# A change to a kernel

A Trainium2 kernel in Tile. Each change is traced through the code before it is run; then its result is given, and at the end why.

## The inputs

From the reference program:

~~~python
D_MODEL = 1024
BATCH = 1
SEQ = 1024
DEPTH = 1
GRID_W = 64
HEAD_DIM_A = 128
N_Q_HEADS_A = 8
N_KV_HEADS_A = 2
ROPE_THETA = 10000.0
Q_BLOCK = 128
HEAD_DIM_B = 64
N_HEADS_PER_DIL = 4
DIL_PAIRS = ((128, 1), (512, 4), (2048, 16))
N_HEADS_B = N_HEADS_PER_DIL * len(DIL_PAIRS)
BAND_BLOCK = 64
N_REL_BUCKETS = 32
REL_MAX_DIST = 1024
D_FF = 4 * D_MODEL
D_PLE = 256
NORM_EPS = 1e-6
NEG_INF = -1e30
SPLIT_SIZES = (
    N_Q_HEADS_A * HEAD_DIM_A,
    N_KV_HEADS_A * HEAD_DIM_A,
    N_KV_HEADS_A * HEAD_DIM_A,
    N_HEADS_B * HEAD_DIM_B,
    N_HEADS_B * HEAD_DIM_B,
    N_HEADS_B * HEAD_DIM_B,
    D_MODEL,
    D_MODEL,
)
D_IN_PROJ = sum(SPLIT_SIZES)
kernel_name = "hybrid_gqa_axialrope_dilated_swa_sqrelu_ple"
_drawn_inputs = setup_inputs
def setup_inputs(seed: int = 0) -> dict:
    key = jax.random.key(seed)
    ks = jax.random.split(key, 20)
    f32 = jnp.float32
    def w(k, shape, fan_in):
        return jax.random.normal(k, shape, f32) * (fan_in ** -0.5)
    def gain(k, shape):
        return 1.0 + 0.05 * jax.random.normal(k, shape, f32)
    return {
        "x": jax.random.normal(ks[0], (BATCH, SEQ, D_MODEL), f32),
        "p": jax.random.normal(ks[1], (DEPTH, BATCH, SEQ, D_PLE), f32),
        "norm_mix_g": gain(ks[2], (DEPTH, D_MODEL)),
        "w_in": w(ks[3], (DEPTH, D_MODEL, D_IN_PROJ), D_MODEL),
        "b_gate": 0.02 * jax.random.normal(ks[4], (DEPTH, 2 * D_MODEL), f32),
        "q_norm_g": gain(ks[5], (DEPTH, HEAD_DIM_A)),
        "k_norm_g": gain(ks[6], (DEPTH, HEAD_DIM_A)),
        "rel_bias": 0.5 * jax.random.normal(ks[7], (N_REL_BUCKETS, N_HEADS_B), f32),
        "w_out_a": w(ks[8], (DEPTH, N_Q_HEADS_A * HEAD_DIM_A, D_MODEL), N_Q_HEADS_A * HEAD_DIM_A),
        "w_out_b": w(ks[9], (DEPTH, N_HEADS_PER_DIL * HEAD_DIM_B, D_MODEL), N_HEADS_PER_DIL * HEAD_DIM_B),
        "w_out": w(ks[10], (DEPTH, D_MODEL, D_MODEL), D_MODEL),
        "norm_mlp_g": gain(ks[11], (DEPTH, D_MODEL)),
        "w_ff1": w(ks[12], (DEPTH, D_MODEL, D_FF), D_MODEL),
        "w_ff2": w(ks[13], (DEPTH, D_FF, D_MODEL), D_FF),
        "norm_ple_g": gain(ks[14], (DEPTH, D_MODEL)),
        "w_ple_gate": w(ks[15], (DEPTH, D_MODEL, D_MODEL), D_MODEL),
        "w_ple": w(ks[16], (DEPTH, D_PLE, D_MODEL), D_PLE),
        "final_norm_g": gain(ks[17], (D_MODEL,)),
    }
def setup_inputs(seed=0):
    import zlib
    import numpy as np
    out = dict(_drawn_inputs(seed))
    spreads = {}
    factors = {'norm_mix_g': 8.0,
     'b_gate': 8.0,
     'q_norm_g': 8.0,
     'k_norm_g': 8.0,
     'norm_ple_g': 200.0,
     'norm_mlp_g': 6.028,
     'p': 3.615,
     'w_ple_gate': 5.135,
     'w_ple': 3.623}
    for name, (base, spread) in spreads.items():
        noise = np.random.default_rng([zlib.crc32(name.encode()), seed]).standard_normal(out[name].shape)
        drawn = base * np.exp(spread * noise) if base else spread * noise
        out[name] = __import__('jax').numpy.asarray(drawn.astype(out[name].dtype))
    for name, factor in factors.items():
        out[name] = (out[name] * factor).astype(out[name].dtype)
    return out
~~~

## The kernel

This version passes the check below. Parts that the changes do not touch are left out, as marked.

~~~python
import math
from contextlib import ExitStack
import numpy as np
import concourse.bass as bass
import concourse.tile as tile
from concourse import mybir
from concourse.masks import make_identity
F32 = mybir.dt.float32
F32R = mybir.dt.float32r
I32 = mybir.dt.int32
AF = mybir.ActivationFunctionType
ALU = mybir.AluOpType
AX = mybir.AxisListType
P = 128
S = 1024
D = 1024
NT = S // P
KD = D // P
GRID_W = 64
HA, HKV, DA = 8, 2, 128
# ... lines 21 to 24 left out
FF = 4096
DPLE = 256
EPS = 1e-6
# ... lines 28 to 31 left out
C_QA, C_KA, C_VA = 0, 1024, 1280
C_QB, C_KB, C_VB = 1536, 2304, 3072
C_GA = 3840
# ... lines 35 to 40 stand in the diff
    n = np.abs(rel)
    max_exact = nb // 2
    large = max_exact + (np.log(np.maximum(n, 1) / max_exact)
                         / math.log(REL_MAX_DIST / max_exact)
                         * (nb - max_exact)).astype(np.int32)
    large = np.minimum(large, nb - 1)
    return ret + np.where(n < max_exact, n, large).astype(np.int32)
def shape_constants():
    inv = np.power(np.float32(ROPE_THETA), -np.arange(0, 64, 2, dtype=np.float32) / np.float32(64))
    tok = np.arange(S)
    cos = np.zeros((S, 2, 2, 32), np.float32)
    sin = np.zeros((S, 2, 2, 32), np.float32)
    for half, pos in enumerate((tok // GRID_W, tok % GRID_W)):
# ... lines 54 to 64 left out
class Ring:
    def __init__(self, slots):
        self.slots, self.i = list(slots), 0
    def next(self):
        s = self.slots[self.i % len(self.slots)]
        self.i += 1
        return s
class Region:
    def __init__(self, tc, name, dtype, side, space=None):
        kw = {"space": space} if space is not None else {"side": side}
        self.pool = tc.alloc_tile_pool(name=name, bufs=1, **kw)
        self.name, self.dtype, self.n = name, dtype, 0
    def take(self, n):
        self.n += 1
        t = self.pool.tile([P, n], self.dtype, name=f"{self.name}{self.n}")
        return t[:, :]
    def ring(self, k, n):
        return Ring([self.take(n) for _ in range(k)])
    def close(self):
        self.pool.release()
def v3(ap, k):
    return ap.rearrange("p (k c) -> p k c", k=k)
class Winograd:
    SIDE = {1: "a11", 2: "a12", 3: "s4", 4: "a22", 5: "s1", 6: "s2", 7: "s3"}
    def __init__(self, layer, units, ps, outs, sums, operand, a22_units=1):
        self.l, self.nc, self.a22_units = layer, layer.nc, a22_units
        self.units, self.ps, self.outs, self.sums, self.operand = units, ps, outs, sums, operand
    def half(self, n):
# ... lines 93 to 95 left out
        return tuple(v3(self.units.next(), 8) for _ in range(2))
# ... lines 97 to 101 left out
        for i, src in enumerate((x, y)):
            self.l.split(*self.cut(o, i), src)
        return self.cut(o, 0), self.cut(o, 1)
    def early(self, j, w):
        raw = v3(self.l.raw2.next(), KD)
# ... lines 107 to 114 left out
        own = self.half(1024)
# ... lines 116 to 124 left out
        ps = self.ps.next()
# ... lines 126 to 128 left out
    def pair(self, j, ops, finish, dil=1):
        return Pair(self, j, ops, finish, dil)
    def run(self, jobs, cur=None):
        jobs = list(jobs)
        for i, (j, w, finish, dil) in enumerate(jobs):
            if cur is None:
                cur = self.early(j, w)
            p = self.pair(j, cur[2], finish, dil)
            if i == 0:
                self.late(*cur)
            p.mm(1, 2)
            cur = self.early(*jobs[i + 1][:2]) if i + 1 < len(jobs) else None
            p.mm(6, 5)
            p.first()
            if cur:
                self.late(*cur)
            p.mm(7, 3, 4)
            p.second()
class Pair:
    def __init__(self, wino, j, ops, finish, dil):
        self.w, self.nc, self.j, self.o, self.p, self.finish, self.dil = wino, wino.nc, j, ops, {}, finish, dil
# ... lines 150 to 156 left out
    def add(self, out, a, i, op=ALU.add):
# ... lines 158 to 170 left out
class Layer:
    def __init__(self, tc, io, scratch):
        self.tc, self.nc, self.io, self.dr = tc, tc.nc, io, scratch
    def load(self, out, in_):
        self.nc.sync.dma_start(out, in_)
    def split(self, hi, lo, src, eng=None):
        self.nc.scalar.activation(hi, src, AF.Copy)
        (eng or self.nc.vector).tensor_tensor(out=lo, in0=src, in1=hi.bitcast(F32), op=ALU.subtract)
# ... lines 179 to 187 left out
    def rsqrt(self, y, x, t):
        v = self.nc.vector
        v.tensor_scalar(y.bitcast(I32), x.bitcast(I32), 1, None, op0=ALU.logical_shift_right)
        v.tensor_scalar(y.bitcast(I32), y.bitcast(I32), -1, 0x5F3759DF, op0=ALU.mult, op1=ALU.add)
        for _ in range(3):
            v.tensor_tensor(out=t, in0=y, in1=y, op=ALU.mult)
            v.scalar_tensor_tensor(t, t, -0.5, x, op0=ALU.mult, op1=ALU.mult)
            v.scalar_tensor_tensor(y, t, 1.5, y, op0=ALU.add, op1=ALU.mult)
    def row_rstd(self, x, junk):
        sm = self.small.next()
        ss, xe, y, t = (sm[:, i:i + 1] for i in range(4))
# ... lines 199 to 202 left out
    def norm_tile(self, x, gain, xs, ps, hi, lo, junk=None):
        nc = self.nc
        r = self.row_rstd(x, xs if junk is None else junk)
        nc.vector.scalar_tensor_tensor(xs, x, r, gain, op0=ALU.mult, op1=ALU.mult)
# ... lines 207 to 210 left out
        self.load(out, bass.AP(tensor=g.tensor, offset=g.offset, ap=[[0, P], [1, g.shape[0]]]))
    def w_chunk(self, w, c0, ring, kd=KD, cols=P):
        raw = v3(self.raw.next(), kd)
        self.load(raw, w[:, c0:c0 + cols].rearrange("(k p) c -> p k c", p=P))
        hi, lo = v3(ring.next(), kd), v3(ring.next(), kd)
        self.split(hi, lo, raw)
        return hi, lo
    def w_rows(self, w, r0, c0, cols, ring, eng=None):
        n = 1024 // cols
        raw = v3(self.raw.next(), n)
        self.load(raw, w[r0 * P:(r0 + n) * P, c0:c0 + cols].rearrange("(k p) c -> p k c", p=P))
        hi, lo = v3(ring.next(), n), v3(ring.next(), n)
# ... lines 223 to 229 left out
    def run(self):
        tc, nc, io = self.tc, self.nc, self.io
        base = Region(tc, "base", F32, "left")
        self.ident = base.take(128)
# ... lines 234 to 236 left out
        self.rq = base.take(64)
        self.qss = base.take(64)
        self.qtmp = base.take(64)
        raw = base.take(4096)
        self.raw = Ring([raw[:, 1024 * i:1024 * i + 1024] for i in range(4)])
        self.raw2 = Ring([raw[:, 2048 * i:2048 * i + 2048] for i in range(2)])
        self.gain = base.ring(1, 1024)
        self.g_ring = Ring([base.take(1024), self.gain.slots[0]])
        pad = Region(tc, "pad", F32, "right")
        pad.take(8)
        psum = Region(tc, "psum", F32, None, space=bass.MemoryType.PSUM)
        self.psum = psum.take(4096)
# ... lines 249 to 255 stand in the diff
        pad.close()
        psum.close()
        base.close()
    def mix_inputs(self):
        tc, nc, io = self.tc, self.nc, self.io
        rh = Region(tc, "rh", F32R, "right")
        hT = [v3(rh.take(8192), KD) for _ in range(2)]
        wt = rh.ring(N_WT, 1024)
        w_in = io["w_in"][0]
        ps_v, ps_t = Ring(self.bank[:4]), Ring(self.bank2[2:])
        fw = Region(tc, "fw", F32, "left")
        fx = fw.take(5 * 1024)
        slots = [fx[:, 1024 * i:1024 * i + 1024] for i in range(5)]
# ... lines 269 to 278 left out
        def weights_b(i):
            wb.extend(self.w_rows(w_in, 4 * i, C_VB + 512, 256, w_ring))
        def v_mm(y, w):
            ps = ps_v.next()[:, :512 if w is wa else 256]
            sl = slice(y * P, (y + 1) * P)
# ... lines 284 to 286 left out
        def v_out(ps, y, w):
            sl = slice(y * P, (y + 1) * P)
            n = 512 if w is wa else 256
            st = vst.next()[:, :n]
# ... lines 291 to 312 left out
        xs, rs = {}, {}
        def fetch(t):
            xs[t] = x_ring.next()
            self.load(xs[t], io["x"][0, t * P:(t + 1) * P, :])
        def rstd(ts):
            sm = self.small.next()
            ss, xe, y, tt = (sm[:, 2 * i:2 * i + 2] for i in range(4))
# ... lines 320 to 326 left out
        def norm(t):
            sl = slice(t * P, (t + 1) * P)
# ... lines 329 to 334 left out
        def differences(t):
            f0, f1 = xs[t], xs[t + 4]
            b11, b21, b12, b22 = (y[:, o:o + 512] for y in (f0, f1) for o in (0, 512))
            sl = slice(t * P, (t + 1) * P)
# ... lines 339 to 388 left out
        own = [slots[4]]
# ... lines 390 to 396 left out
        wv.close()
        fz = Region(tc, "fz", F32, "left")
        own.append(fz.take(1024))
        wi.run(jobs, cur)
        fz.close()
        ht.close()
# ... lines 403 to 417 stand in the diff
        self.s_ring, self.pt_ring = fb.ring(6, 512), fb.ring(6, 512)
        def gate_half(c, h):
            if h == 0:
                self.gw = self.w_chunk(w_in, C_GA + c * P, wt)
                self.gst = self.g_ring.next()
            w, st, ps = self.gw, self.gst, self.bank[h if c == 2 * N_GW else 0]
            hs = slice(h * 512, h * 512 + 512)
            for k in range(KD):
                self.mm3([ps], (w[0][:, k, :], w[1][:, k, :]), [(hT[0][:, k, hs], hT[1][:, k, hs])],
                         k == 0, k == KD - 1)
# ... lines 428 to 436 left out
        def operands(g, pair):
            qT, kT, vv = q_ring.next(), k_ring.next(), v_ring.next()
            self.load_qk(g, pair, qT, kT)
# ... lines 440 to 442 left out
            return qT, kT, v3(vv, 9)
        steps = [(g, pair, m) for g in range(3) for pair in range(2) for m in range(4 if g < 2 else 2)]
        got = {(0, 0): operands(0, 0)}
        fill = gates()
# ... lines 447 to 453 stand in the diff
                if step:
                    g, pair, m = step
                    if m == 0 and (g, pair) != (2, 1):
# ... lines 457 to 465 left out
                sc_ = new if step else None
                if n in (9, 17, 21):
                    self.store_nd((9, 17, 21).index(n))
# ... lines 469 to 491 stand in the diff
        tab = tmp[0:64, 3 * NOFF:3 * NOFF + P]
        nc.vector.memset(tab, 0.0)
        nc.gpsimd.dma_start(hot, io["bucket_hot"].rearrange("p (g n) -> p g n", g=3))
        nc.gpsimd.dma_start(tab[0:N_REL_BUCKETS, 0:12], io["rel_bias"])
        nc.vector.memset(tab[32:33, 0:12], -BIG)
        for g in range(3):
            pb = ps.next()[:, :NOFF]
            nc.tensor.matmul(pb, lhsT=tab, rhs=hot[:, g, :], start=True, stop=True)
            o = st[:, NOFF * (g % 2):NOFF * (g % 2) + NOFF]
            nc.vector.tensor_scalar(o, pb, -1.0, None, op0=ALU.mult)
# ... lines 502 to 529 left out
    def load_v(self, g, pair, vv):
        nc = self.nc
        src = self.dr["vb"][g][:, pair * P:(pair + 1) * P]
# ... lines 533 to 551 left out
    def scores_b(self, step, qT, kT, vv):
# ... lines 553 to 556 left out
        ps = self.ps_sc.next()
        for j, (i, w0, _) in enumerate(tiles):
# ... lines 559 to 563 left out
        for j, (i, _, _) in enumerate(tiles):
            lo = 64 if g == 0 and i == 0 else 0
            hi = 192 if g == 0 and i == NT - 1 else nk
# ... lines 567 to 579 left out
    def turn_b(self, step, p, vv):
        nc = self.nc
        pts = []
        for hh in range(2):
            pp, pt = self.ps_pt.next(), self.pt_ring.next()
# ... lines 585 to 595 left out
        for j, (_, _, vt) in enumerate(tiles):
# ... lines 597 to 620 left out
    def weights_b(self, mix):
# ... lines 622 to 628 left out
        mx, z, tt = (mix[:, 288 + 32 * i:320 + 32 * i].rearrange("p (t h) -> p t h", t=NT) for i in range(3))
# ... lines 630 to 634 left out
        v.tensor_tensor(out=z, in0=e[:, 0], in1=den[:, 0], op=ALU.mult)
        for g in (1, 2):
            v.tensor_tensor(out=tt, in0=e[:, g], in1=den[:, g], op=ALU.mult)
            v.tensor_tensor(out=z, in0=z, in1=tt, op=ALU.add)
        v.reciprocal(z, z)
        for g in range(3):
            v.tensor_tensor(out=e[:, g], in0=e[:, g], in1=z, op=ALU.mult)
        pw = self.ps_w[0:96, 0:P]
        nc.tensor.transpose(pw, w, self.ident)
# ... lines 644 to 653 stand in the diff
                for hh in range(2):
                    self.load(w[64 * hh:64 * hh + 64, :],
                              bass.AP(tensor=wd.tensor, offset=wd.offset + (HG * g + 2 * pair + hh) * S,
                                      ap=[[0, 64], [1, S]]))
                v.tensor_tensor(out=u, in0=u, in1=w, op=ALU.mult)
                if g:
                    v.tensor_tensor(out=acc, in0=acc, in1=u, op=ALU.add)
# ... lines 661 to 667 stand in the diff
        self.gain_row(own, g)
# ... lines 669 to 677 stand in the diff
        ph = v3(ps, n)
        v.tensor_tensor(out=v3(t1[:, :w], n), in0=ph, in1=cos.unsqueeze(1).to_broadcast([P, n, DA]), op=ALU.mult)
        for part in range(2):
            o, i = part * 32, (1 - part) * 32
            for hf in range(2):
                a, b = hf * 64 + o, hf * 64 + i
# ... lines 684 to 711 stand in the diff
                self.rope(ps[:, :n * P], n, tc_[:, t, :], ts_[:, t, :], t1, t2)
                if blk == 0:
                    xe, y, tt = sm[:, 2:4], sm[:, 4:6], sm[:, 6:8]
                    nc.vector.tensor_scalar(xe, sm[:, 0:2], 1.0 / DA, EPS, op0=ALU.mult, op1=ALU.add)
                    self.rsqrt(y, xe, tt)
# ... lines 717 to 736 stand in the diff
        self.oA = [v3(self.ro.take(8192), HA) for _ in range(2)]
# ... lines 738 to 758 stand in the diff
            ps = s_ps.next()
            self.mm3([ps[:, 0:512], ps[:, 512:1024]], (q[0][:, sl], q[1][:, sl]),
                     [tuple(self.kT[i][:, kv, c * 512:(c + 1) * 512] for i in range(2)) for c in range(2)],
# ... lines 762 to 768 stand in the diff
            return p
        def weights(u, probs, kc, o):
            pp = t_ps.next()
            for j in range(4):
                nc.tensor.transpose(pp[:, j * P:(j + 1) * P], probs[j][:, kc * P:(kc + 1) * P], self.ident)
            pt = pt_ring.next()
            pt = (pt[:, 0:512], pt[:, 512:1024])
            self.split(pt[0], pt[1], pp)
            return u, pt, kc, o
        def values(u, pt, kc, o):
            kv = u // 2 // (HA // HKV)
            self.mm3([o], tuple(self.vA[i][:, kc, kv * P:(kv + 1) * P] for i in range(2)), [pt],
                     kc == 0, kc == NT - 1)
        def finish(u, o):
            h, half = divmod(u, 2)
            ou, rb = ou_ring.next(), rb_ring.next()
            nc.scalar.activation(ou, o, AF.Copy)
            rden = dens[u][:, 4:8]
            nc.vector.reciprocal(rden, dens[u][:, 0:4])
            for j in range(4):
                self.load(self.dr["rd"][u, j], rden[:, j:j + 1])
            rd = self.dr["rd"][u]
            self.load(rb, bass.AP(tensor=rd.tensor, offset=rd.offset, ap=[[0, P], [1, 512]]))
            nc.vector.tensor_tensor(out=ou, in0=ou, in1=rb, op=ALU.mult)
            hs = slice(half * 512, half * 512 + 512)
            self.split(self.oA[0][:, h, hs], self.oA[1][:, h, hs], ou)
# ... lines 795 to 797 left out
        def flush():
            while late:
                args = late.pop(0)
                values(*args)
                if args[2] == NT - 1:
                    finish(args[0], args[3])
        for u in range(nu + 1):
            nxt = []
            if u < nu:
                dens[u] = den_ring.next()
# ... lines 808 to 813 stand in the diff
                    new = [weights(u - 1, probs, kc, o) for kc in (2 * j, 2 * j + 1)]
                    flush()
                    late += new
            probs = nxt
# ... lines 818 to 824 stand in the diff
            ob = self.raw.next()
            self.load(ob, self.dr["ob"][pair])
            self.split(self.oB[0][:, pair, :], self.oB[1][:, pair, :], ob)
    def mix_outputs(self):
        tc, nc, io = self.tc, self.nc, self.io
        rm, rwt, wo0 = (Region(tc, n, d, "left") for n, d in (("m", F32), ("rwt", F32R), ("wo", F32R)))
        self.left = [rm, rwt, wo0]
        m = v3(rm.take(8192), KD)
        wt = rwt.ring(8, 1024)
        wo = [(wo0.take(1024), wo0.take(1024)) for _ in range(4)]
# ... lines 835 to 837 left out
        for c in range(KD):
            wa = self.w_chunk(io["w_out_a"][0], c * P, wt)
            raw = v3(self.raw.next()[:, :256], 2)
# ... lines 841 to 855 left out
            nc.vector.tensor_tensor(out=ga, in0=ga, in1=ya, op=ALU.mult)
            nc.vector.tensor_tensor(out=gb, in0=gb, in1=yb, op=ALU.mult)
            nc.vector.tensor_tensor(out=m[:, c, :], in0=ga, in1=gb, op=ALU.add)
        fg.close()
        self.ro.close()
        self.rc = Region(tc, "rc", F32R, "right")
# ... lines 862 to 868 stand in the diff
        gm = self.gain.next()
        self.gain_row(gm, io["norm_mlp_g"][0])
        for k in range(KD):
            if k >= 4:
                s = self.wc.next()
                wo.append((s[:, :1024], s[:, 1024:]))
            raw = self.raw.next()
            self.load(raw, io["w_out"][0][k * P:(k + 1) * P, :])
            self.split(wo[k][0], wo[k][1], raw)
        ps_m, ps_t = Ring(self.bank2[:2]), Ring(self.bank2[2:])
        def scale(t, x, xs):
            r = self.row_rstd(x, xs)
            nc.vector.scalar_tensor_tensor(xs, x, r, gm, op0=ALU.mult, op1=ALU.mult)
        def turn(t, xs):
            sl = slice(t % 4 * P, t % 4 * P + P)
            ps = ps_t.next()
            for k in range(KD):
                nc.tensor.transpose(ps[:, k * P:(k + 1) * P], xs[:, k * P:(k + 1) * P], self.ident)
            for i in range(2):
                nc.scalar.activation(hf[2 * i + t // 4][:, :, sl], v3(ps[:, 512 * i:512 * i + 512], 4), AF.Copy)
        for t in range(NT):
            sl = slice(t * P, (t + 1) * P)
            x, xs = x_ring.next(), x_ring.next()
# ... lines 892 to 908 left out
        for region in self.left[::-1]:
            region.close()
    def up(self):
        tc, nc, io = self.tc, self.nc, self.io
        w1 = io["w_ff1"][0]
        left = []
        def pair_tile(name, n):
            region = Region(tc, name, F32R, "left")
            left.append(region)
            return [tuple(v3(region.take(2048), 4) for _ in range(2)) for _ in range(n)]
        b11, b21 = pair_tile("ha", 2)
        b22, t1 = pair_tile("hb", 2)
        t2, t3, t4 = pair_tile("hc", 3)
        f11, f12, f21, f22 = (v3(a, 4) for a in self.hf)
        tiles = [a[:, o:o + 1024] for a in (self.hf[i] for i in (0, 3, 1, 2)) for o in (0, 1024)]
        s_hf, s_own = tiles[6:], [self.g_ring.slots[0], self.rs]
        def presplit():
# ... lines 926 to 932 stand in the diff
                    self.load(raw, src[:, o:o + 512])
                    self.split(hi, raw.bitcast(F32R), raw)
# ... lines 935 to 954 stand in the diff
        n_pair = FF // 256
        wi = Winograd(self, Ring([x[:, o:o + 1024] for x in self.wc.slots for o in (0, 1024)]), Ring(self.bank),
                      Ring(tiles[:6]), lambda j: s_hf if j and j % 2 == 0 else s_own,
                      {1: b11, 2: b21, 3: b22, 4: t4, 5: t1, 6: t2, 7: t3}, a22_units=2)
        self.split(*b11, f11)
        self.split(*b21, f21)
# ... lines 961 to 963 left out
        self.split(*t1, f11)
        x1 = wi.early(*job(1)[:2])
# ... lines 966 to 972 left out
        a, b = wi.pair(0, x0[2], relu2), wi.pair(1, x1[2], relu2)
# ... lines 974 to 978 left out
        wi.late(*x1)
        a.mm(7, 3, 4)
        a.second()
        cur = wi.early(*job(2)[:2])
# ... lines 983 to 988 stand in the diff
        tc, nc, io = self.tc, self.nc, self.io
        w2 = io["w_ff2"][0]
        v, g = nc.vector, nc.gpsimd
# ... lines 992 to 998 stand in the diff
        x = self.x = st
        def fetch(b):
            t = [v3(raw.next(), 2) for _ in range(4)]
            r0 = 4 * b
            for i in range(2):
                self.load(t[i], self.dr["u"][r0 + 2 * i:r0 + 2 * i + 2].rearrange("c p t -> p c t"))
                self.load(t[2 + i], w2[(r0 + 2 * i) * P:(r0 + 2 * i + 2) * P, :].rearrange("(c p) d -> p c d", p=P))
            return t
        def plan(b, t):
            a11, a12, a21, a22 = (t[i][:, :, 512 * j:512 * j + 512] for j in range(2) for i in range(2))
            b11, b12, b21, b22 = (t[2 + i][:, :, 512 * j:512 * j + 512] for i in range(2) for j in range(2))
            s1, s2, s3, s4, t1, t2, t3, t4 = (v3(a, 2) for a in st)
            h = g if b else v
            g.tensor_tensor(out=s1, in0=a21, in1=a22, op=ALU.add)
            h.tensor_tensor(out=t1, in0=b12, in1=b11, op=ALU.subtract)
            g.tensor_tensor(out=s2, in0=s1, in1=a11, op=ALU.subtract)
            h.tensor_tensor(out=t2, in0=b22, in1=t1, op=ALU.subtract)
            g.tensor_tensor(out=s4, in0=a12, in1=s2, op=ALU.subtract)
            g.tensor_tensor(out=s3, in0=a11, in1=a21, op=ALU.subtract)
            h.tensor_tensor(out=t3, in0=b22, in1=b12, op=ALU.subtract)
            h.tensor_tensor(out=t4, in0=t2, in1=b21, op=ALU.subtract)
            return [(0, a11, b11), (1, a12, b21), (4, s1, t1), (5, s2, t2), (2, s4, b22), (6, s3, t3), (3, a22, t4)]
        def cut(src, eng=None):
            d = self.wc.next()
            hi, lo = v3(d[:, :1024], 2), v3(d[:, 1024:], 2)
            self.split(hi, lo, src, eng)
            return hi, lo
        def product(i, a, b, first):
            ca, cb = cut(a), cut(b)
            for h in range(2):
                ps = ps_r.next()
                for q in range(2):
                    sl = slice((2 * h + q) * P, (2 * h + q + 1) * P)
                    for k in range(2):
                        self.mm3([ps[:, q * 512:(q + 1) * 512]], (ca[0][:, k, sl], ca[1][:, k, sl]),
                                 [(cb[0][:, k, :], cb[1][:, k, :])], k == 0, k == 1)
                o = acc[i][:, h * 1024:(h + 1) * 1024]
                if first:
# ... lines 1037 to 1045 stand in the diff
            for i, a in enumerate(halves(home)):
                nc.gpsimd.dma_start(a, src[i])
            return halves(home)
        def fetch_u(home, n, i):
            nc.gpsimd.dma_start(v3(home, 2), self.dr["us"][2 * n:2 * n + 2, i].rearrange("c p t -> p c t"))
            return v3(home, 2)
        def fetch_x(*rows):
            for r in rows:
# ... lines 1054 to 1070 stand in the diff
        self.gain_row(gp, io["norm_ple_g"][0])
        wg = [fetch_hl(wc[1], wgs[0])]
        fetch_x(7)
        wg += [fetch_hl(wc[2 + i], wgs[1 + i]) for i in range(2)]
        def gather(t, c, add, sub=()):
            p = slice(t % 4 * 512, t % 4 * 512 + 512)
            o = x[t][:, 512 * c:512 * c + 512]
            for i in add:
                v.tensor_tensor(out=o, in0=o, in1=acc[i][:, p], op=ALU.add)
# ... lines 1080 to 1091 left out
        def row(r):
            sl = slice(r * P, (r + 1) * P)
# ... lines 1094 to 1099 left out
        ple = Ple(self, gp, wg, wc[4:], pa, [self.raw.slots[i] for i in (0, 1, 2)], self.raw.slots[3])
        with tc.manual_schedule(engines={mybir.EngineType.PE}):
# ... lines 1102 to 1105 left out
            fa.close()
            rg = Region(tc, "rg", F32R, "left")
            rg_ = [rg.take(2048) for _ in range(7)]
            for r in range(4, NT):
                if r == 4:
                    wg += [fetch_hl(rg_[i], wgs[3 + i]) for i in range(5)]
                    ple.wp = [fetch_hl(rg_[5 + i], self.dr["wps"][i]) for i in range(2)]
                row(r)
# ... lines 1114 to 1125 stand in the diff
        self.l, self.nc, self.gain, self.wg = layer, layer.nc, gain, wg
# ... lines 1127 to 1133 stand in the diff
        l.load(pr, l.io["p"][0, 0, t * P:(t + 1) * P, :])
# ... lines 1135 to 1169 stand in the diff
            for k in range(KD):
                l.mm3([pg], (hi[:, k, :], lo[:, k, :]), [tuple(w[:, cs] for w in self.wg[k])], k == 0, k == KD - 1)
            nc.scalar.activation(s[:, cs], pg, AF.Sigmoid)
            for k in range(2):
                l.mm3([pp], (pT[0][:, k, :], pT[1][:, k, :]), [tuple(w[:, cs] for w in self.wp[k])], k == 0, k == 1)
# ... lines 1175 to 1180 stand in the diff
        l.rsqrt(r, xe, tt)
        for c in range(2):
            cs = slice(c * 512, c * 512 + 512)
            v.scalar_tensor_tensor(y[:, cs], s[:, cs], r, self.gf[:, cs], op0=ALU.mult, op1=ALU.mult)
            l.load(l.io["out"][0][t * P:(t + 1) * P, cs], y[:, cs])
_INS = ["x", "p", "norm_mix_g", "w_in", "b_gate", "q_norm_g", "k_norm_g", "rel_bias",
        "w_out_a", "w_out_b", "w_out", "norm_mlp_g", "w_ff1", "w_ff2",
        "norm_ple_g", "w_ple_gate", "w_ple", "final_norm_g"]
def build(nc, shapes):
    io = {}
    for name, (shape, dt) in shapes.items():
        io[name[3:]] = nc.dram_tensor(name, shape, dt, kind="ExternalInput").ap()
    io["out"] = nc.dram_tensor("out_0_dram", (1, S, D), F32, kind="ExternalOutput").ap()
    scratch = {}
# ... lines 1195 to 1201 stand in the diff
        Layer(tc, io, scratch).run()
def kernel(**inputs):
    import concourse.bacc as bacc
# ... lines 1205 to 1216 left out
~~~

## The check

Each version is built for the chip and then run in the instruction-level simulator with its race detector on. The run must end, and the outputs must be finite and agree with the reference within bounds. A version can fail by a data race, a semaphore race, a deadlock, NaN or inf, wrong values, a read of memory that it has not written, or a refusal by the build. The simulator fills memory that was never written with NaN and refuses most reads of bytes that still belong to an earlier tile. Tile gives a tile its slot at its first write; tiles of one tag take their slots in the order in which the code first writes them, while other ready work may be reordered; a deadlock over slots is found when the kernel is built.

## Change 1, to the kernel above

~~~diff
--- before.py
+++ after.py
@@ -35,6 +35,7 @@
 NOFF = 512
 N_WT = 10
 N_GW = 7
+PLAIN = 1
 def _bucket(rel):
     nb = N_REL_BUCKETS // 2
     ret = (rel > 0).astype(np.int32) * nb
@@ -249,7 +250,6 @@
         self.bank = [self.psum[:, i * 512:(i + 1) * 512] for i in range(8)]
         self.bank2 = [self.psum[:, i * 1024:(i + 1) * 1024] for i in range(4)]
         self.mix_inputs()
-        self.attend_a()
         self.mix_outputs()
         self.up()
         self.down()
@@ -403,15 +403,13 @@
         fw.close()
         sc = [self.psum[:, o:o + 1024].rearrange("p (h k) -> p h k", h=2) for o in (2048, 3072)]
         self.ps_sc, self.ps_pt, self.ps_u = Ring(sc), Ring(self.bank[2:4]), Ring(self.bank[1:2])
-        fq = Region(tc, "fq", F32, "right")
-        q_ring, k_ring = [fq.take(1024)], [fq.take(1152)]
-        fm = Region(tc, "fm", F32, "right")
-        q_ring = Ring(q_ring + [fm.take(1024)])
-        k_ring = Ring(k_ring + [fm.take(1152)])
+        fq, fm, fk = (Region(tc, n, F32, "right") for n in ("fq", "fm", "fk"))
+        qk = fq.take(1024), fq.take(1152)
         u_ring = self.u_ring = fm.ring(2, 1024)
         tabs = [v3(fm.take(1024), NT) for _ in range(2)]
         gtmp = fm.take(256)
         self.nd = fm.take(192).rearrange("p (g i e) -> p g i e", g=3, i=NT)
+        q_ring, k_ring = (Ring([a, fk.take(n)]) for a, n in zip(qk, (1024, 1152)))
         fb = Region(tc, "fb", F32, "left")
         bias = fb.take(3584)
         v_ring = fb.ring(3, 1152)
@@ -447,7 +445,8 @@
         with tc.manual_schedule(engines={mybir.EngineType.PE}):
             for _ in range(2 * KD):
                 next(fill)
-            self.rope_tables("k_norm_g", tabs, gtmp)
+            for _ in self.rope_tables("k_norm_g", tabs, gtmp):
+                pass
             sc_, pt_ = None, None
             for n in range(len(steps) + 2):
                 step = steps[n] if n < len(steps) else None
@@ -469,23 +468,27 @@
             for _ in fill:
                 pass
         fb.close()
+        fk.close()
         self.kv = Region(tc, "kv", F32R, "left")
         self.kT = [v3(self.kv.take(2048), HKV) for _ in range(2)]
         self.vA = [v3(self.kv.take(2048), NT) for _ in range(2)]
+        self.rq_pools = [Region(tc, "rq0", F32R, "left")]
+        self.qr = [[self.rq_pools[0].take(1024) for _ in range(2)]]
+        self.fp1 = Region(tc, "fp1", F32, "left")
+        self.p_late = [self.fp1.take(1024) for _ in range(4)]
+        halves = [a[:, o:o + 512] for a in self.p_late for o in (0, 512)]
+        t_ring, stage = Ring(halves[:6]), Ring(halves[6:])
         fa = Region(tc, "fa", F32, "left")
+        mix = fa.take(512)
         tabs = [v3(fa.take(1024), NT) for _ in range(2)] + tabs
-        t_ring = fa.ring(4, 512)
-        stage = fa.ring(2, 512)
-        mix = fa.take(512)
-        self.rope_tables("q_norm_g", tabs[:2], gtmp)
-        self.qkv_a(w_in, wt, hT, tabs, t_ring, stage, lambda: self.weights_b(mix),
-                   self.merge_b(Ring([a[:, :S] for r in (q_ring, k_ring, u_ring) for a in r.slots])))
-        fa.close()
-        fm.close()
-        fq.close()
-        self.rq_pool = Region(tc, "rq", F32R, "left")
-        self.qr = [[self.rq_pool.take(1024) for _ in range(2)] for _ in range(2)]
-        rh.close()
+        beside = self.merge_b(qk[0], Ring([qk[1][:, :S]] + u_ring.slots))
+        with tc.manual_schedule(engines={mybir.EngineType.PE}):
+            self.qkv_a(w_in, wt, hT, tabs, gtmp, t_ring, stage, lambda: self.weights_b(mix), beside)
+            fa.close()
+            fm.close()
+            fq.close()
+            rh.close()
+            self.attend_a()
     def bias_rows(self, tmp, st, ps):
         nc, io = self.nc, self.io
         hot = v3(tmp[0:64, :3 * NOFF], 3)
@@ -644,10 +647,9 @@
         rows = mix[0:96, 384:512]
         nc.vector.tensor_copy(rows, pw)
         self.load(self.dr["wd"].rearrange("g h (t p) -> (g h t) p", p=P), rows)
-    def merge_b(self, ring):
+    def merge_b(self, acc, ring):
         v, wd = self.nc.vector, self.dr["wd"]
         for pair in range(2):
-            acc = ring.next()
             for g in range(3):
                 u, w = ring.next() if g else acc, ring.next()
                 self.load(u, self.dr["ub"][g, pair])
@@ -661,7 +663,7 @@
                 if g == 2:
                     self.load(self.dr["ob"][pair], acc)
                 yield
-    def rope_tables(self, name, tabs, gtmp):
+    def rope_tables(self, name, tabs, gtmp, eng=None):
         nc, io = self.nc, self.io
         g = io[name][0]
         own, other = gtmp[:, 0:P], gtmp[:, P:2 * P]
@@ -669,9 +671,11 @@
         for part in range(2):
             self.load(other.rearrange("p (h i d) -> p h i d", h=2, i=2)[:, :, part, :],
                       bass.AP(tensor=g.tensor, offset=g.offset + 32 * (1 - part), ap=[[0, P], [64, 2], [1, 32]]))
-        for tab, src, gg in ((tabs[0], "rope_cos", own), (tabs[1], "rope_sin", other)):
+        for tab, src in zip(tabs, ("rope_cos", "rope_sin")):
             self.load(tab, io[src].rearrange("(t p) d -> p t d", p=P))
-            nc.gpsimd.tensor_tensor(out=tab, in0=tab, in1=gg.unsqueeze(1).to_broadcast([P, NT, P]), op=ALU.mult)
+        for tab, gg in zip(tabs, (own, other)):
+            yield (eng or nc.gpsimd).tensor_tensor(out=tab, in0=tab, in1=gg.unsqueeze(1).to_broadcast([P, NT, P]),
+                                                   op=ALU.mult)
     def rope(self, ps, n, cos, sin, t1, t2):
         v = self.nc.vector
         w = n * DA
@@ -684,28 +688,41 @@
                 v.tensor_tensor(out=v3(t2[:, :w], n)[:, :, a:a + 32], in0=ph[:, :, b:b + 32],
                                 in1=sin[:, a:a + 32].unsqueeze(1).to_broadcast([P, n, 32]), op=ALU.mult)
         v.tensor_tensor(out=t1[:, :w], in0=t1[:, :w], in1=t2[:, :w], op=ALU.add)
-    def qkv_a(self, w_in, wt, hT, tabs, t_ring, stage, after_kv, beside):
+    def qkv_a(self, w_in, wt, hT, tabs, gtmp, t_ring, stage, after_kv, beside):
         nc = self.nc
-        ps_a, ps_t = Ring(self.bank[4:]), Ring(self.bank[2:4] + self.bank[:1])
+        ps_a, ps_t = Ring(self.bank[4:]), Ring(self.bank[2:4])
         self.ps_w = self.bank[1]
+        q_tabs = self.rope_tables("q_norm_g", tabs[:2], gtmp, nc.vector)
+        self.turns = []
+        def turn(blk, t, t1, n):
+            sl = slice(t * P, (t + 1) * P)
+            pp = ps_t.next()[:, :n * P]
+            for h in range(n):
+                nc.tensor.transpose(pp[:, h * P:(h + 1) * P], t1[:, h * P:(h + 1) * P], self.ident)
+            if blk == 0:
+                self.split(self.kT[0][:, :, sl], self.kT[1][:, :, sl], v3(pp, 2))
+            else:
+                st, h0 = stage.next(), (blk - 1) * 4
+                nc.scalar.activation(st, pp, AF.Copy)
+                self.load(self.dr["qd"][h0:h0 + 4, :, sl].rearrange("h p t -> p h t"), v3(st, 4))
         for blk in range(3):
             c0 = (C_KA, C_QA, C_QA + 512)[blk]
             w = []
             for kk in range(4):
                 w += self.w_rows(w_in, 2 * kk, c0, 512, wt)
-            if blk == 1:
-                after_kv()
             for t in range(NT):
                 sl = slice(t * P, (t + 1) * P)
                 ps = ps_a.next()
                 for k in range(KD):
                     self.mm3([ps], (hT[0][:, k, sl], hT[1][:, k, sl]), [w[k]], k == 0, k == KD - 1)
+                if len(self.turns) == 2:
+                    self.turns.pop(0)()
                 t1, t2 = t_ring.next(), t_ring.next()
                 n = 2 if blk == 0 else 4
                 tc_, ts_ = (tabs[2], tabs[3]) if blk == 0 else (tabs[0], tabs[1])
                 sm = self.small.next()
                 for h in range(n):
-                    ss = sm[:, h:h + 1] if blk == 0 else self.qss[:, t * HA + (blk - 1) * 4 + h:][:, 0:1]
+                    ss = sm[:, h:h + 1] if blk == 0 else self.q_scale(self.qss, 4 * blk - 4 + h, t)
                     nc.scalar.activation(t2[:, h * P:(h + 1) * P], ps[:, h * P:(h + 1) * P], AF.Square, accum_out=ss)
                 if blk == 0:
                     self.split(self.vA[0][:, t, :], self.vA[1][:, t, :], ps[:, 256:512])
@@ -717,20 +734,28 @@
                     for h in range(2):
                         nc.vector.tensor_scalar(t1[:, h * P:(h + 1) * P], t1[:, h * P:(h + 1) * P],
                                                 y[:, h:h + 1], None, op0=ALU.mult)
-                pp = ps_t.next()[:, :n * P]
-                for h in range(n):
-                    nc.tensor.transpose(pp[:, h * P:(h + 1) * P], t1[:, h * P:(h + 1) * P], self.ident)
-                if blk == 0:
-                    self.split(self.kT[0][:, :, sl], self.kT[1][:, :, sl], v3(pp, 2))
-                else:
-                    st, h0 = stage.next(), (blk - 1) * 4
-                    nc.scalar.activation(st, pp, AF.Copy)
-                    if blk == 1 and t > 0:
-                        next(beside, None)
-                    self.load(self.dr["qd"][h0:h0 + 4, :, sl].rearrange("h p t -> p h t"), v3(st, 4))
-        nc.vector.tensor_scalar(self.qss, self.qss, 1.0 / DA, EPS, op0=ALU.mult, op1=ALU.add)
-        self.rsqrt(self.rq, self.qss, self.qtmp)
-        nc.vector.tensor_scalar(self.rq, self.rq, DA ** -0.5, None, op0=ALU.mult)
+                self.turns.append(lambda a=(blk, t, t1, n): turn(*a))
+                if blk == 0 and t >= NT - 2:
+                    next(q_tabs)
+                if blk == 1 and t == 2:
+                    after_kv()
+                if blk == 1 and t >= 4 or blk == 2 and t < 2:
+                    next(beside)
+                if blk == 2 and t == 3:
+                    self.load_q(0)
+            if blk:
+                x, r, tt = (a[:, 32 * blk - 32:32 * blk] for a in (self.qss, self.rq, self.qtmp))
+                nc.vector.tensor_scalar(x, x, 1.0 / DA, EPS, op0=ALU.mult, op1=ALU.add)
+                self.rsqrt(r, x, tt)
+                nc.vector.tensor_scalar(r, r, DA ** -0.5, None, op0=ALU.mult)
+    @staticmethod
+    def q_scale(a, h, t):
+        i = h // 4 * 32 + 4 * t + h % 4
+        return a[:, i:i + 1]
+    def load_q(self, h):
+        raw, q = self.raw.next(), self.qr[h % 2]
+        self.load(raw, self.dr["qd"][h])
+        self.split(q[0], q[1], raw)
     def attend_a(self):
         tc, nc = self.tc, self.nc
         self.ro = Region(tc, "ro", F32R, "right")
@@ -738,21 +763,18 @@
         self.oB = [v3(self.ro.take(2048), 2) for _ in range(2)]
         rp = Region(tc, "rp", F32R, "right")
         pt_ring = rp.ring(6, 1024)
-        f0, f1, fp = (Region(tc, n, F32, "left") for n in ("fp0", "fp1", "fp"))
-        p_ring = Ring([f.take(1024) for f in (f0, f1) for _ in range(4)])
+        self.rq_pools.append(Region(tc, "rq1", F32R, "left"))
+        self.qr.append([self.rq_pools[1].take(1024) for _ in range(2)])
+        f0, fp = (Region(tc, n, F32, "left") for n in ("fp0", "fp"))
+        p_ring = Ring([f0.take(1024) for _ in range(4)] + self.p_late)
         ou_ring, rb_ring = fp.ring(3, 512), fp.ring(3, 512)
         den_ring = fp.ring(4, 8)
         s_ps, t_ps, o_ps = Ring(self.bank2[:2]), Ring(self.bank[4:7]), Ring(self.bank[7:])
-        qh = {}
         def scores(u, j):
             h, half = divmod(u, 2)
-            if half == 0 and j == 0:
-                q = self.qr[h % 2]
-                raw = self.raw.next()
-                self.load(raw, self.dr["qd"][h])
-                self.split(q[0], q[1], raw)
-                qh[h] = q
-            q = qh[h]
+            if half == 0 and j == 0 and h:
+                self.load_q(h)
+            q = self.qr[h % 2]
             kv = h // (HA // HKV)
             t = half * 4 + j
             sl = slice(t * P, (t + 1) * P)
@@ -762,7 +784,7 @@
                      True, True)
             nm = self.small.next()[:, 0:1]
             nc.vector.tensor_reduce(out=nm, in_=ps, axis=AX.X, op=ALU.max, negate=True)
-            r = self.rq[:, t * HA + h:t * HA + h + 1]
+            r = self.q_scale(self.rq, h, t)
             nc.vector.tensor_tensor(out=nm, in0=nm, in1=r, op=ALU.mult)
             p = p_ring.next()
             nc.scalar.activation(p, ps, AF.Exp, bias=nm, scale=r, accum_out=dens[u][:, j:j + 1])
@@ -808,6 +830,8 @@
             for j in range(4):
                 if u < nu:
                     nxt.append(scores(u, j))
+                if self.turns:
+                    self.turns.pop(0)()
                 if u > 0:
                     if j == 0:
                         o = o_ps.next()
@@ -818,7 +842,7 @@
             if u == 1:
                 self.merged_b()
         flush()
-        for region in (rp, fp, f1, f0, self.rq_pool, self.kv):
+        for region in (rp, fp, f0, self.rq_pools[1], self.fp1, self.rq_pools[0], self.kv):
             region.close()
     def merged_b(self):
         for pair in range(2):
@@ -862,7 +886,7 @@
         self.rf = [Region(tc, n, F32, "right") for n in ("rfa", "rfb")]
         fx = Region(tc, "fx", F32, "right")
         self.wc = self.rc.ring(6, 2048)
-        self.hf = [self.rf[i].take(2048) for i in (0, 1, 1, 0)]
+        self.hf = [self.rf[i].take(2048) for i in (0, 0, 1, 1)]
         hf = [v3(a, 4) for a in self.hf]
         self.rs = self.rf[1].take(1024)
         x_ring = fx.ring(4, 1024)
@@ -926,7 +950,7 @@
             spare = self.gain.next()
             raw, hi = spare[:, :512], spare[:, 512:].bitcast(F32R)
             w2, wg, wp = io["w_ff2"][0], io["w_ple_gate"][0], io["w_ple"][0]
-            chunks = [("w2s", k, w2[FF - 512 + k * P:][:P]) for k in range(4)]
+            chunks = [("w2s", k, w2[512 * PLAIN + k * P:][:P]) for k in range(4)]
             chunks += [("wgs", k, wg[k * P:][:P]) for k in range(KD)] + [("wps", k, wp[k * P:][:P]) for k in range(2)]
             for name, k, src in chunks:
                 for o in (0, 512):
@@ -935,20 +959,24 @@
                     yield
                     for i, a in enumerate((hi.bitcast(F32), raw)):
                         self.load(self.dr[name][k, i, :, o:o + 512], a)
+                    yield
         pre = presplit()
         def relu2(j, i, u):
             nc.scalar.activation(u, u, AF.Relu)
             nc.scalar.activation(u, u, AF.Square)
             c = 2 * j + i
-            next(pre, None)
-            if c < FF // P - 4:
+            if c // 4 != PLAIN:
                 self.load(self.dr["u"][c], u)
+                if c and c != 4 * PLAIN + 4:
+                    next(pre, None)
+                next(pre, None)
                 return
+            if c % 4 == 0:
+                next(pre, None)
             hi = self.gain.next()
-            hi, lo = hi.bitcast(F32R), u.bitcast(F32R)
-            self.split(hi, lo, u)
-            for n, a in enumerate((hi.bitcast(F32), u)):
-                self.load(self.dr["us"][c - FF // P + 4, n], a)
+            self.split(hi.bitcast(F32R), u.bitcast(F32R), u)
+            for n, a in enumerate((hi, u)):
+                self.load(self.dr["us"][c % 4, n], a)
         def job(j):
             return j, w1[:, 256 * j:256 * j + 256], relu2, 1
         v = nc.vector
@@ -983,6 +1011,8 @@
         b.mm(7, 3, 4)
         b.second()
         wi.run([job(j) for j in range(2, n_pair)], cur)
+        for _ in pre:
+            pass
         for region in left[::-1]:
             region.close()
     def down(self):
@@ -992,7 +1022,7 @@
         fs, fa, fr = (Region(tc, n, F32, s) for n, s in (("fsum", "left"), ("facc", "left"), ("fraw", "right")))
         st = [fs.take(1024) for _ in range(8)]
         acc = [fa.take(2048) for _ in range(7)]
-        raw = Ring([self.raw2.slots[0], self.hf[2], self.raw2.slots[1], self.hf[1], self.hf[0], self.hf[3]]
+        raw = Ring([self.raw2.slots[0], self.hf[2], self.hf[3], self.raw2.slots[1], self.hf[1], self.hf[0]]
                    + [fr.take(2048) for _ in range(2)])
         ps_r = Ring(self.bank2)
         nb = FF // 512
@@ -1037,9 +1067,9 @@
                     nc.scalar.activation(o, ps, AF.Copy)
                 else:
                     v.tensor_tensor(out=o, in0=o, in1=ps, op=ALU.add)
-        for b in range(nb - 1):
-            for i, pa, pb in plan(b, fetch(b)):
-                product(i, pa, pb, b == 0)
+        for n, b in enumerate([b for b in range(nb) if b != PLAIN]):
+            for i, pa, pb in plan(n, fetch(b)):
+                product(i, pa, pb, n == 0)
         def halves(home):
             return home[:, :1024], home[:, 1024:]
         def fetch_hl(home, src):
@@ -1054,17 +1084,17 @@
                 self.load(x[r], self.dr["x1"][r * P:(r + 1) * P, :])
         for region in (fr, *self.rf[::-1]):
             region.close()
-        rpa, rw = Region(tc, "rpa", F32R, "right"), Region(tc, "rw", F32R, "right")
-        pa = rpa.ring(2, 512)
-        rw_ = [rw.take(2048) for _ in range(7)]
+        rw = [Region(tc, f"rw{i}", F32R, "right") for i in range(4)]
+        homes = [[r.take(2048) for _ in range(n)] for r, n in zip(rw, (2, 2, 2, 1))]
+        pa = rw[1].ring(2, 512)
         wc = [self.wc.slots[(self.wc.i + 2 + i) % 6] for i in range(6)]
         w2s, wgs = self.dr["w2s"], self.dr["wgs"]
-        u = [[fetch_u(home, n, i) for n, home in enumerate(homes)] for i, homes in enumerate((rw_[1:3], rw_[5:]))]
-        w = [fetch_hl(rw_[0], w2s[0])]
+        u = [[fetch_u(home, n, i) for n, home in enumerate(homes)] for i, homes in enumerate((homes[0], homes[2]))]
+        w = [fetch_hl(homes[3][0], w2s[0])]
         fetch_x(0, 4, 1, 5)
-        w.append(fetch_hl(rw_[3], w2s[1]))
+        w.append(fetch_hl(homes[1][0], w2s[1]))
         fetch_x(3)
-        w.append(fetch_hl(rw_[4], w2s[2]))
+        w.append(fetch_hl(homes[1][1], w2s[2]))
         fetch_x(2, 6)
         w.append(fetch_hl(wc[0], w2s[3]))
         gp = self.gain.next()
@@ -1114,12 +1144,14 @@
                 if r == 4:
                     ple.scale(0)
                 elif r == 6:
-                    ple.turn(0)
+                    ple.turn_p(0)
+                    ple.turn_x(0)
                     ple.scale(1)
-            rw.close()
+            rw[3].close()
+            rw[2].close()
             fy = Region(tc, "fy", F32, "right")
-            ple.run(fy.ring(12, 1024))
-        for region in (rg, fs, fy, rpa, self.rc):
+            ple.run(fy.ring(6, 1024))
+        for region in (rg, fs, fy, *rw[1::-1], self.rc):
             region.close()
 class Ple:
     def __init__(self, layer, gain, wg, act, pa, xs, p):
@@ -1127,7 +1159,7 @@
         self.act, self.pa, self.xs = Ring(act), pa, Ring(xs)
         self.p_ring = Ring([p[:, 256 * i:256 * i + 256] for i in range(4)])
         self.ps_t, self.ps_g, self.ps_p = Ring(layer.bank2[:1]), Ring(layer.bank[2:6]), Ring(layer.bank[6:])
-        self.n, self.ready = {}, {}
+        self.n, self.pT, self.act_of = {}, {}, {}
     def scale(self, t):
         l, nc = self.l, self.nc
         pr, xs, x = self.p_ring.next(), self.xs.next(), l.x[t]
@@ -1135,35 +1167,34 @@
         r = l.row_rstd(x, xs)
         nc.vector.scalar_tensor_tensor(xs, x, r, self.gain, op0=ALU.mult, op1=ALU.mult)
         self.n[t] = pr, xs
-    def turn(self, t):
+    def turn_p(self, t):
         l, nc = self.l, self.nc
-        pr, xs = self.n.pop(t)
-        ps = self.ps_t.next()
+        pr, _ = self.n[t]
+        ps = self.ps_g.next()
         for c in range(2):
             nc.tensor.transpose(ps[:, c * P:(c + 1) * P], pr[:, c * P:(c + 1) * P], l.ident)
-        pu, unit = self.pa.next(), self.act.next()
-        pT = [v3(pu[:, 256 * i:256 * i + 256], 2) for i in range(2)]
+        pu = self.pa.next()
+        self.pT[t] = pT = [v3(pu[:, 256 * i:256 * i + 256], 2) for i in range(2)]
         l.split(pT[0], pT[1], v3(ps[:, :256], 2))
-        ps = self.ps_t.next()
+    def turn_x(self, t):
+        l, nc = self.l, self.nc
+        _, xs = self.n.pop(t)
+        unit, ps = self.act.next(), self.ps_t.next()
         for k in range(KD):
             nc.tensor.transpose(ps[:, k * P:(k + 1) * P], xs[:, k * P:(k + 1) * P], l.ident)
-        hi, lo = (v3(unit[:, 1024 * i:1024 * i + 1024], KD) for i in range(2))
+        self.act_of[t] = hi, lo = [v3(unit[:, 1024 * i:1024 * i + 1024], KD) for i in range(2)]
         l.split(hi, lo, v3(ps, KD))
-        self.ready[t] = pT, hi, lo
     def run(self, st):
         l, self.st = self.l, st
         self.gf = l.g_ring.slots[0]
         l.gain_row(self.gf, l.io["final_norm_g"])
         for t in range(NT):
-            if t + 1 < NT:
-                self.turn(t + 1)
-            if t + 2 < NT:
-                self.scale(t + 2)
-            self.finish(t, *self.ready.pop(t))
-    def finish(self, t, pT, hi, lo):
+            self.finish(t)
+    def finish(self, t):
         l, nc, v = self.l, self.nc, self.nc.vector
         s, y = self.st.next(), self.st.next()
         sm = l.small.next()
+        pT, (hi, lo) = self.pT.pop(t), self.act_of.pop(t)
         for c in range(2):
             cs = slice(c * 512, c * 512 + 512)
             pg, pp = self.ps_g.next(), self.ps_p.next()
@@ -1175,6 +1206,11 @@
             v.tensor_tensor(out=s[:, cs], in0=s[:, cs], in1=pp, op=ALU.mult)
             v.tensor_tensor(out=s[:, cs], in0=s[:, cs], in1=l.x[t][:, cs], op=ALU.add)
             nc.scalar.activation(y[:, cs], s[:, cs], AF.Square, accum_out=sm[:, c:c + 1])
+            if c == 0 and t + 1 < NT:
+                self.turn_p(t + 1)
+                self.turn_x(t + 1)
+            if c == 1 and t + 2 < NT:
+                self.scale(t + 2)
         xe, r, tt = sm[:, 2:3], sm[:, 3:4], sm[:, 4:5]
         v.tensor_tensor(out=xe, in0=sm[:, 0:1], in1=sm[:, 1:2], op=ALU.add)
         v.tensor_scalar(xe, xe, 1.0 / D, EPS, op0=ALU.mult, op1=ALU.add)
@@ -1195,7 +1231,7 @@
     for name, shape in (("vb", (3, S, 256)), ("qb", (3, 2, P, S)), ("kb", (3, 2, P, S)),
                         ("row", (3, HG, NOFF)), ("vec", (3, HG, P, NOFF)),
                         ("ub", (3, 2, P, S)), ("nd", (3, S, 2 * HG)), ("wd", (3, HG, S)), ("ob", (2, P, S)), ("gd", (16, P, S)), ("qd", (HA, P, S)),
-                        ("rd", (2 * HA, 4, P)), ("x1", (S, D)), ("u", (FF // P - 4, P, S)),
+                        ("rd", (2 * HA, 4, P)), ("x1", (S, D)), ("u", (FF // P, P, S)),
                         ("us", (4, 2, P, S)), ("w2s", (4, 2, P, D)), ("wgs", (KD, 2, P, D)), ("wps", (2, 2, P, D))):
         scratch[name] = nc.dram_tensor("s_" + name, shape, F32, kind="Internal").ap()
     with tile.TileContext(nc) as tc:
~~~

### Trace

1. The hunks in order:
   - `PLAIN = 1`. `attend_a` moves out of `run` into the end of `mix_inputs`.
   - Right regions become fq, fm, fk; left regions become kv, rq0, fp1, fa. `t_ring` and `stage` are halves of `p_late`.
   - `merge_b` takes a fixed `acc`. `rope_tables` becomes a generator.
   - `qkv_a` delays its transposes by two tiles through `self.turns`. `q_scale` re-indexes `qss` and `rq`. `load_q(0)` is issued early.
   - `attend_a` takes the last four slots of `p_ring` from `p_late` and opens rq1.
   - `hf` and the `raw` ring are reordered. `presplit` and `relu2` treat FF block 1 as the presplit one, with a second yield.
   - `down` skips block 1. rpa/rw split into four regions, and fy shrinks to 6 slots.
   - `Ple.turn` splits into `turn_p` and `turn_x`. DRAM `u` gets 32 chunks.

2. Space, since the pools are near full. For qkv_a, in bytes: pad 32, rh 26624×4=106496, fq 8704, fm (2048+2048+256+192)×4=18176, base's printed takes 6464×4=25856, kv 32768, rq0 8192, fp1 16384, fa (512+2048)×4=10240. The sum is 226848, where the old phase had 223264. The old `attend_a` held 25856+32768+16384+32768+12416+81920+24576+32=226720 and was built. The new peak is 128 bytes above that proven total and 2528 below 224 KiB (229376). The Trainium skill puts the usable part nearer 208 KiB, yet the passing build already exceeds that, so that reservation cannot apply as such here. Lines 234-236, also in base, are unseen, so a small residual doubt stays.

3. Region nesting. The right side opens rh, fq, fm, fk and closes fk, fm, fq, rh. The left side opens kv, rq0, fp1, fa, closes fa, then opens rq1, fp0, fp and closes fp, fp0, rq1, fp1, rq0, kv. Both are last-in first-out.

4. Do the generators run out? `merge_b` yields 2×3=6 times. `next(beside)` runs for blk 1 at t=4..7 and blk 2 at t=0,1, also six, so no StopIteration. `q_tabs` yields twice and is advanced at blk 0, t=6 and t=7. The first `next` loads own, other and both tables; blk 1 then finds both tables multiplied. `after_kv()` at blk 1, t=2 writes `wd` before the first `next(beside)` at t=4.

5. `merge_b` buffers. Each pair takes w0, u1, w1, u2, w2 from three slots: qk[1][:, :1024] and two u slots. At any g only u and w are live beside `acc`, which is fq's first tile. fk is closed, but neither argument lies in fk. Sound.

6. Delayed turns. With tile index i, the pop at i runs turn i-2 before `t_ring.next()`. The six halves serve three tiles, so slot pair i%3 is rewritten at i+3, after turn i. Is `qd[0]` complete for `load_q(0)` at blk 2, t=3 (i=19)? Blk 1, t=7 is i=15, popped at i=17, so its store precedes the load in program order and Tile orders the two.

7. The two turns left over, i=22 and 23, run in `attend_a` at u=0, j=0 and j=1. Their t1 and stage live in fp1, not in the closed fa. `p_ring` gives u=0 the four fp0 slots; p_late comes at u=1, after both turns in program order. Their banks 2 and 3 are shared with `s_ps` slot 1, and the accesses are to the same `psum` tile, so Tile adds the bank dependencies. Heads 4-7 of `qd` are first loaded at u=8.

8. `q_scale`: h=5, t=3 gives 32+12+1=45. Blk 2 writes h=4*2-4+1=5 at the same index, and the finishing slice for blk 2 is 32:64. For blk 1, h=3, t=7 gives 31, within 0:32. Scores read `rq` by the same function. `load_q` for h=1 comes at u=2, after qr[1] is appended; `h and` skips head 0, already in qr[0].

9. Does the manual PE order now covering `attend_a` make a cycle? Iteration u writes four probability slots while weights of u-1 read the other four; u+1 reuses those of u-1, read in the previous iteration. Bank 7: at j=0 the flush runs u-2's last values and `finish` before u-1's first `values`, which waits one flush. Each wait points backwards in program order. The 6 pt slots hold two pairs in flight. New regions over rh and fa wait only on earlier users.

10. The shared gain slot in `up`. `presplit` holds its split in gain until its second step, while `relu2` for c=4..7 overwrites gain. c=0 takes one step (split). c=1,2,3 take two each (store, split). c=4 takes one (store), leaving nothing pending. c=4..7 then use gain freely. c=8 takes one (split), and c=9..31 two each. Steps: 1+6+1+1+46=55 of 56; the 28 halves end with one store pending, and `for _ in pre: pass` runs it. This needs c=0 before 1..3 and c=4 before 5. `a.second()` precedes `b.second()` in print; the order of i inside `Pair` (lines 158-170) is left out.

11. Block agreement. Chunks read w2 rows 512+k*128 for k 0..3. `us[c % 4]` holds c=4..7, the same FF rows. `down` runs b=0,2,...,7 with `first` at n=0. `u` is 32 chunks, so b=7 reads 28..31, all written; chunks 4..7 are never read. Consistent.

12. Tail regions. homes are 2, 2, 2, 1 units of 8192 bytes, plus pa 4096 in rw[1], the old total. Closing rw[3] and rw[2] frees 24576 bytes; fy needs 6×4096=24576. Those regions hold u's low part and w2s[0]; pa stays in rw[1] until the end. In the comprehension that reuses `homes`, the outermost iterable is evaluated from the outer list, so the name is safe. `rw[1::-1]` closes rw1, then rw0.

13. `Ple`. Rows 4 and 6 give scale(0), turn_p(0), turn_x(0), scale(1). finish(t) pops pT and act_of for t before turning t+1, which scale made earlier. Two pa and two act slots cover t and t+1; three xs cover the scaled tiles. At t=7 nothing more is turned. `turn_p` takes one of four `ps_g` banks with 256 columns, inside 2 KiB.

14. Operands: the DVE table multiply reads SBUF; the relu2 split writes gain through a float32r view as before. No fault followed. The riskiest new access is the gain overwrite at c=4, closed by `if c % 4 == 0: next(pre, None)`. The qkv_a space total is the remaining doubt. The forecast is a pass.

Verdict before the run: it passes the check (chance of passing: 80 in 100).

### Result

The version passed the check. It also gave the right result on a Trainium2 chip.

## Why change 1 passed

A near version produced NaN or inf:

~~~text
NonfiniteError: s_wps has 65536 nan elements, 50%
~~~

From that version to this one:

~~~diff
--- before.py
+++ after.py
@@ -960,4 +960,5 @@
                     for i, a in enumerate((hi.bitcast(F32), raw)):
                         self.load(self.dr[name][k, i, :, o:o + 512], a)
+                    yield
         pre = presplit()
         def relu2(j, i, u):
@@ -967,6 +968,10 @@
             if c // 4 != PLAIN:
                 self.load(self.dr["u"][c], u)
+                if c and c != 4 * PLAIN + 4:
+                    next(pre, None)
                 next(pre, None)
                 return
+            if c % 4 == 0:
+                next(pre, None)
             hi = self.gain.next()
             self.split(hi.bitcast(F32R), u.bitcast(F32R), u)
@@ -1007,4 +1012,6 @@
         b.second()
         wi.run([job(j) for j in range(2, n_pair)], cur)
+        for _ in pre:
+            pass
         for region in left[::-1]:
             region.close()
~~~

The weak spot is the single gain buffer. `presplit` keeps a half's `raw` and `hi` in it until the store after the next resume, while `relu2` takes `self.gain.next()` for chunks 4 to 7. By the code there are 14 chunks of two halves, so 28 halves and now 56 yields. In chunk order c=0 advances once, c=1 to 3 twice each, c=4 once under `if c % 4 == 0:`, c=8 once and c=9 to 31 twice each: 55. After c=4, eight advances have stored four halves and nothing is pending when gain is overwritten. `for _ in pre:` makes the 56th, the last store.

The near version yielded once per half and advanced once for each of 28 chunks. Storing half 28 needed a 29th advance, which nothing made. So the second half of the last `wps` chunk stayed unwritten in both its hi and lo planes: 128 × 512 = 65536 elements in each, half of one 128 × 1024 read. That fits the message, and the simulator's NaN fill of unwritten memory makes it visible. The message does not name the slice, so `wps[1]` at `o` 512 is likely. The near version also left the fourth half pending in gain when c=4 overwrote it; that would likely have given wrong `w2s` values (not run alone).

The trace in hindsight. The forecast was right. Step 10 decided it: 55 of 56 advances, nothing pending after c=4, and the drain doing the last store. Step 10 asks too much where it needs c=0 before 1..3: c=0 to 3 make seven advances in any order, and with c=4 after them and before 5 to 7 nothing is pending when gain is overwritten. Step 14 names only the c=4 overwrite as the riskiest access, but the near version's message comes from the missing last store, which step 10 also closed. Step 10 rests on the left-out order of `i` inside `Pair`, and step 2 on left-out takes in base; the passing run settles both for this version.

To carry over. When a generator holds data in a shared buffer between a yield and a later store, count its resumes against its yields, including the one that performs the last store, and check that nothing is pending when the buffer is reused.
